# A change to a kernel

A Trainium2 kernel in Tile for eight cores. Each change is traced through the code before it is run; then its result is given, and at the end why.

## The inputs

From the reference program:

~~~python
D_MODEL = 2048
BATCH = 1
SEQ = 256
DEPTH = 1
N_META = 16
D_MIX = 2 * D_MODEL
D_CONV = D_MIX // 2
CONV_GROUPS = 16
SHORT_CONV_W = 3
D_SSM = D_MIX - D_CONV
SSM_HEAD_DIM = 64
SSM_HEADS = D_SSM // SSM_HEAD_DIM
SSM_GROUPS = 8
SSM_HEADS_PER_GROUP = SSM_HEADS // SSM_GROUPS
SSM_STATE = 128
SSM_CONV_W = 4
CHUNK = 128
SSD_FRONT_PAD = CHUNK - N_META
D_XBC = D_SSM + 2 * SSM_GROUPS * SSM_STATE
D_IN_PROJ = 3 * D_CONV + D_SSM + D_XBC + SSM_HEADS
D_FF = 4 * D_MODEL
EPS = 1e-6
DT_MIN = 1e-3
DT_MAX = 1e-1
kernel_name = "hymba_shortconv_ssd_hybrid_layer"
_first_inputs = setup_float32
_narrow_inputs = setup_float32
~~~

The reference program's inputs, by name, type and shape, before any split over the cores:

~~~text
x: bfloat16 [1, 256, 2048]
meta_tokens: bfloat16 [16, 2048]
w_in: bfloat16 [1, 2048, 12320]
short_conv_w: bfloat16 [1, 3, 2048]
conv_norm_g: bfloat16 [1, 2048]
ssm_conv_w: bfloat16 [1, 4, 4096]
ssm_conv_b: bfloat16 [1, 4096]
dt_bias: bfloat16 [1, 32]
a_log: bfloat16 [1, 32]
d_skip: bfloat16 [1, 32]
ssm_norm_g: bfloat16 [1, 2048]
w_out: bfloat16 [1, 4096, 2048]
pre_mix_g: bfloat16 [1, 2048]
post_mix_g: bfloat16 [1, 2048]
pre_mlp_g: bfloat16 [1, 2048]
post_mlp_g: bfloat16 [1, 2048]
w_ff1: bfloat16 [1, 2048, 8192]
w_ff2: bfloat16 [1, 8192, 2048]
~~~

## The kernel

This version passes the check below.

~~~python
import numpy as np
import ml_dtypes
import concourse.bass as bass
from concourse import mybir
BF = mybir.dt.bfloat16
F32 = mybir.dt.float32
ACT = mybir.ActivationFunctionType
OP = mybir.AluOpType
AX = mybir.AxisListType
G8 = [list(range(8))]
EPS = 1e-6
T = 272
M = 16
N = 256
KD = 16
def input_shard_spec():
    c8 = ("core_a", "core_b", "hbm")
    return {
        "short_conv_w": (None, None, c8),
        "conv_norm_g": (None, c8),
        "dt_bias": (None, c8),
        "a_log": (None, c8),
        "d_skip": (None, c8),
        "ssm_norm_g": (None, c8),
        "w_ff1": (None, None, c8),
        "w_ff2": (None, c8, None),
    }
def _consts():
    b = {}
    p = np.arange(128)
    b["ident"] = np.eye(128)
    b["mneg"] = np.where(p[None, :] < p[:, None], -1e30, 0.0)
    b["sel32"] = (p[:, None] % 16 == np.arange(32)[None, :] % 16) * 1.0
    b["cmb"] = ((p[:, None] % 32) == (p[None, :] % 32)) / 2048.0
    s = np.zeros((128, 512))
    sa = np.zeros((128, 64))
    na = np.zeros((128, 4))
    for h in range(4):
        for g in range(3):
            s[32 * g + h, h * 128:(h + 1) * 128] = 1
            sa[32 * g + h, h * 16:(h + 1) * 16] = 1
            na[32 * g + h, h] = -1
    b["selh"] = s
    b["sela"] = sa
    b["nega"] = na
    e = np.zeros((128, 256))
    bm = np.zeros((128, 256))
    for h in range(4):
        e[h, h * 64:(h + 1) * 64] = 1
        bm[h * 16:(h + 1) * 16, h * 64:(h + 1) * 64] = 1
    b["exp64"] = e
    b["bmask"] = bm
    offs, cols, o = {}, [], 0
    for k, v in b.items():
        offs[k] = (o, v.shape[1])
        o += v.shape[1]
        cols.append(v)
    return np.concatenate(cols, 1).astype(ml_dtypes.bfloat16), offs
def kernel(tc, ins, outs):
    nc = tc.nc
    out = outs[0]
    V, S, P, PE, SP = nc.vector, nc.scalar, nc.gpsimd, nc.tensor, nc.sync
    cb_np, cbo = _consts()
    cb_d = nc.inline_tensor(cb_np, "cb")
    NCB = cb_np.shape[1]
    with tc.sbuf_pool(name="w", bufs=1) as wp, \
            tc.sbuf_pool(name="t", bufs=2) as tp, tc.psum_pool(name="pb", bufs=4) as pb, \
            tc.psum_pool(name="ps", bufs=4) as ps:
        def big(name):
            return pb.tile([128, 512], F32, name=name, tag="big")
        def sm(name, dt=F32):
            return ps.tile([128, 512 if dt == F32 else 1024], dt, name=name, tag="sm")
        S.preload_act_table_set("natural_log_exp_and_others")
        pid = nc.partition_id()
        cb = wp.tile([128, NCB - 128], BF, name="cb")
        idt = wp.tile([128, 128], BF, name="idt")
        S.dma_start(out=idt[:], in_=cb_d[:, 0:128])
        def C(k):
            if k == "ident":
                return idt[:, :]
            o, n = cbo[k]
            return cb[:, o - 128:o - 128 + n]
        x_d = ins["x"]
        xn = [tp.tile([128, 2048], BF, name=f"xn{i}", tag="mix") for i in range(2)]
        xmo = wp.tile([64, 2048], BF, name="xmo")
        xm = xmo[0:M, :]
        xo = xmo[32:64, :]
        for i in range(2):
            SP.dma_start(out=xn[i][:], in_=x_d[0, i * 128:(i + 1) * 128, :])
        S.dma_start(out=xm, in_=ins["meta_tokens"][:, :])
        prow = wp.tile([128, 128], BF, name="prow")
        rows = {}
        pos = [0]
        def prows(name, ap, n, q=P):
            rows[name] = pos[0]
            q.dma_start(out=prow[pos[0]:pos[0] + n, :], in_=ap)
            pos[0] += n
        cpv = "(c p) -> c p"
        prows("g0", ins["pre_mix_g"][0, :].rearrange(cpv, p=128), 16, S)
        w_in = ins["w_in"]
        def win_blk(t, c0, n, base, k0=0, k1=KD):
            SP.dma_start(out=t[:, k0:k1, c0:c0 + n],
                         in_=w_in[0, k0 * 128:k1 * 128, bass.ds(pid * n + base, n)].rearrange("(k p) c -> p k c", p=128))
        def wtile(name, n):
            return wp.tile([128, KD, n], BF, name=name)
        w_dt, w_x, w_BC, w_z, w_gc, w_v, w_gb = [wtile(n, c) for n, c in (
            ("w_dt", 4), ("w_x", 256), ("w_BC", 256), ("w_z", 256), ("w_gc", 256), ("w_v", 256), ("w_gb", 256))]
        win_blk(w_dt, 0, 4, 12288)
        for i in range(4):
            win_blk(w_x, 0, 256, 8192, i * 4, i * 4 + 4)
        win_blk(w_BC, 0, 128, 10240)
        win_blk(w_BC, 128, 128, 11264)
        win_blk(w_z, 0, 256, 6144)
        win_blk(w_gc, 0, 256, 2048)
        win_blk(w_v, 0, 256, 4096)
        win_blk(w_gb, 0, 256, 0)
        w_o = wp.tile([128, 4, 2048], BF, name="w_o")
        SP.dma_start(out=w_o[:, 2:4, :], in_=ins["w_out"][0, bass.ds(pid * 256 + 2048, 256), :].rearrange("(k p) c -> p k c", p=128))
        SP.dma_start(out=w_o[:, 0:2, :], in_=ins["w_out"][0, bass.ds(pid * 256, 256), :].rearrange("(k p) c -> p k c", p=128))
        w_1 = wp.tile([128, KD, 1024], BF, name="w_1")
        w1v = ins["w_ff1"][0, :, :].rearrange("(k p) c -> p k c", p=128)
        for i in range(4):
            SP.dma_start(out=w_1[:, i * 4:(i + 1) * 4, :], in_=w1v[:, i * 4:(i + 1) * 4, :])
        w_2 = [wp.tile([128, 2, 2048], BF, name=f"w_2{i}", tag=t) for i, t in enumerate(("w_x", "w_BC", "w_z", "w_23"))]
        w2v = ins["w_ff2"][0, :, :].rearrange("(k p) c -> p k c", p=128)
        for i in range(4):
            SP.dma_start(out=w_2[i][:], in_=w2v[:, i * 2:(i + 1) * 2, :])
        hp = wp.tile([4, 4], BF, name="hp")
        V.memset(hp[:], 0.0)
        for i, k in enumerate(("dt_bias", "a_log", "d_skip")):
            P.dma_start(out=hp[:, i:i + 1], in_=ins[k][0, :].rearrange("(h o) -> h o", o=1))
        P.dma_start(out=cb[:], in_=cb_d[:, 128:NCB])
        cw = ins["ssm_conv_w"]
        cbias = ins["ssm_conv_b"]
        cwr = wp.tile([8, 512], BF, name="cwr")
        V.memset(cwr[:], 0.0)
        for c0, n, base in ((0, 256, 0), (256, 128, 2048), (384, 128, 3072)):
            P.dma_start(out=cwr[0:4, c0:c0 + n], in_=cw[0, :, bass.ds(pid * n + base, n)])
            P.dma_start(out=cwr[4:5, c0:c0 + n], in_=cbias[0:1, bass.ds(pid * n + base, n)])
        prows("cng", ins["conv_norm_g"][0, :].rearrange(cpv, p=128), 2)
        prows("sng", ins["ssm_norm_g"][0, :].rearrange(cpv, p=128), 2)
        prows("scw", ins["short_conv_w"][0, :, :].rearrange("k (c p) -> (k c) p", p=128), 6)
        prows("g1", ins["post_mix_g"][0, :].rearrange(cpv, p=128), 16)
        prows("g2", ins["pre_mlp_g"][0, :].rearrange(cpv, p=128), 16)
        for i in range(2):
            P.dma_start(out=xo[i * 16:(i + 1) * 16, :], in_=x_d[0, bass.ds(pid * 16 + i * 128, 16), :])
        g4 = wp.tile([128, 512], BF, name="g4")
        for j in range(4):
            P.dma_start(out=g4[32 * j:32 * j + 32, :], in_=ins["post_mlp_g"][0:1, j * 512:(j + 1) * 512].broadcast_to([32, 512]))
        eps = wp.tile([128, 1], F32, name="eps")
        V.memset(eps[:], EPS)
        on2k = wp.tile([128, 128], F32, name="on2k")
        V.memset(on2k[:], 1 / 2048)
        on128 = wp.tile([128, 128], BF, name="on128")
        V.memset(on128[:], 1 / 128)
        on1k = wp.tile([128, 128], BF, name="on1k")
        V.memset(on1k[:], 1 / 1024)
        on2048 = wp.tile([128, 128], BF, name="on2048")
        V.memset(on2048[:], 1 / 2048)
        oneb = wp.tile([128, 256], BF, name="oneb")
        V.memset(oneb[:], 1.0)
        one4 = wp.tile([4, T], F32, name="one4")
        V.memset(one4[:], 1.0)
        S3 = wp.tile([128, T], BF, name="S3")
        V.memset(S3[:], 0.0)
        MA = wp.tile([128, 256], BF, name="MA")
        P.memset(MA[:], 0.0)
        XA = wp.tile([128, 256], BF, name="XA")
        P.memset(XA[:], 0.0)
        gcol = wp.tile([128, 16], F32, name="gcol")
        pg = sm("pg", BF)
        PE.transpose(pg[:, 0:16], prow[0:16, :], C("ident")[0:16, 0:16])
        V.tensor_copy(gcol[:], pg[:, 0:16])
        hT = wp.tile([128, KD, T], BF, name="hT")
        ss = wp.tile([128, 4], F32, name="ss")
        for i in range(2):
            for d0 in range(0, 16, 8):
                pt = sm("pt", BF)
                for j in range(8):
                    PE.transpose(pt[:, j * 128:(j + 1) * 128], xn[i][:, (d0 + j) * 128:(d0 + j + 1) * 128], C("ident"))
                V.tensor_tensor(hT[:, d0:d0 + 8, M + i * 128:M + (i + 1) * 128], pt[:, :].rearrange("p (d t) -> p d t", t=128),
                                gcol[:, d0:d0 + 8].unsqueeze(2).broadcast_to([128, 8, 128]), OP.mult)
        pt = sm("pt", BF)
        for d in range(16):
            PE.transpose(pt[:, d * 16:(d + 1) * 16], xm[:, d * 128:(d + 1) * 128], C("ident")[0:M, 0:M])
        V.tensor_tensor(hT[:, :, 0:M], pt[:, 0:256].rearrange("p (d t) -> p d t", t=M), gcol[:].unsqueeze(2).broadcast_to([128, 16, M]), OP.mult)
        pr = sm("pr")
        for i, (src, n, o) in enumerate(((xn[0], 128, M), (xn[1], 128, M + 128), (xm, M, 0))):
            junk = tp.tile([128, 2048], BF, name="junk", tag="rcv")
            S.activation(junk[0:n, :], src[0:n, :], ACT.Square, accum_out=ss[0:n, i:i + 1])
            dg = tp.tile([128, 128], F32, name="dg", tag="dg")
            V.tensor_scalar(dg[0:n, 0:n], C("ident")[0:n, 0:n], ss[0:n, i:i + 1], None, OP.mult)
            PE.matmul(pr[:, o:o + n], on2k[0:n, :], dg[0:n, 0:n], start=True, stop=True)
        rstd = wp.tile([128, T], F32, name="rstd")
        S.activation(rstd[:], pr[:, 0:T], ACT.Ln, bias=eps[:])
        S.activation(rstd[:], rstd[:], ACT.Exp, scale=-0.5)
        rstd2 = wp.tile([128, T], F32, name="rstd2")
        P.tensor_tensor(rstd2[:], rstd[:], rstd[:], OP.mult)
        nrow = pos[0]
        pc = wp.tile([128, 128], F32, name="pc")
        cwc = wp.tile([128, 4, 5], F32, name="cwc")
        pp = sm("pp", BF)
        PE.transpose(pp[:, 0:nrow], prow[0:nrow, :], C("ident")[0:nrow, 0:nrow])
        for i in range(4):
            PE.transpose(pp[:, 128 + i * 8:128 + i * 8 + 8], cwr[:, i * 128:(i + 1) * 128], C("ident")[0:8, 0:8])
        V.tensor_copy(pc[:, 0:nrow], pp[:, 0:nrow])
        V.tensor_scalar(cwc[:], pp[:, 128:160].rearrange("p (a b) -> p a b", b=8)[:, :, 0:5], 0.5, None, OP.mult)
        def col(k, i=0):
            r = rows[k] + i
            return pc[:, r:r + 1]
        pd = sm("pd")
        for c in range(2):
            PE.matmul(pd[:, c:c + 1], C("exp64")[0:4, c * 128:(c + 1) * 128], hp[:, 2:3], start=True, stop=True)
        dcol = wp.tile([128, 2], F32, name="dcol")
        V.tensor_copy(dcol[:], pd[:, 0:2])
        sngh = wp.tile([128, 2], F32, name="sngh")
        V.tensor_scalar(sngh[:], pc[:, rows["sng"]:rows["sng"] + 2], 0.5, None, OP.mult)
        hpf = wp.tile([4, 2], F32, name="hpf")
        V.tensor_copy(hpf[:, 0:1], hp[:, 0:1])
        S.activation(hpf[:, 1:2], hp[:, 1:2], ACT.Exp)
        aneg = wp.tile([4, 1], F32, name="aneg")
        V.tensor_scalar(aneg[:], hpf[:, 1:2], -1.0, None, OP.mult)
        idf = wp.tile([4, 4], F32, name="idf")
        V.tensor_copy(idf[:], C("ident")[0:4, 0:4])
        cmbf = wp.tile([128, 128], F32, name="cmbf")
        P.tensor_copy(cmbf[:], C("cmb"))
        g1b = wp.tile([128, 16, 16], F32, name="g1b")
        P.tensor_copy(g1b[:], pc[:, rows["g1"]:rows["g1"] + 16].unsqueeze(2).broadcast_to([128, 16, 16]))
        g2b = wp.tile([128, 16, 16], F32, name="g2b")
        P.tensor_copy(g2b[:], pc[:, rows["g2"]:rows["g2"] + 16].unsqueeze(2).broadcast_to([128, 16, 16]))
        def proj(name, w, c0, t0, n, m=128):
            p = big(name)
            for k in range(KD):
                PE.matmul(p[0:m, 0:n], w[:, k, c0:c0 + m], hT[:, k, t0:t0 + n], start=(k == 0), stop=(k == KD - 1))
            return p
        pdt = proj("pdt", w_dt, 0, 0, T, m=4)
        u = tp.tile([4, T], F32, name="u", tag="acc")
        V.tensor_tensor(u[:], pdt[0:4, 0:T], rstd[0:4, :], OP.mult)
        ab = tp.tile([4, T], F32, name="ab", tag="se")
        S.activation(ab[:], u[:], ACT.Abs, bias=hpf[:, 0:1])
        S.activation(ab[:], ab[:], ACT.Exp, scale=-1.0)
        lnd = S.activation(ab[:], ab[:], ACT.Ln, bias=1.0)
        with tc.issue_after(lnd.ins):
            pre0 = S.preload_act_table_set("exp_and_others")
        V.tensor_scalar(u[:], u[:], hpf[:, 0:1], 0.0, OP.add, OP.max)
        dcs = wp.tile([4, 2, T], F32, name="dcs")
        V.tensor_tensor(dcs[:, 0, :], u[:], ab[:], OP.add)
        av = tp.tile([4, T], F32, name="av", tag="zr")
        V.tensor_scalar(av[:], dcs[:, 0, :], aneg[:], None, OP.mult)
        V.tensor_tensor_scan(dcs[:, 1, :], one4[:], av[:], 0.0, OP.mult, OP.add)
        V.tensor_copy(S3[0:4, :], dcs[:, 1, :])
        r1 = tp.tile([4, T], F32, name="r1", tag="acc")
        V.tensor_tensor(r1[:], dcs[:, 1, :], S3[0:4, :], OP.subtract)
        md = tp.tile([4, T], BF, name="md", tag="md")
        V.tensor_copy(md[:], r1[:])
        V.tensor_copy(S3[32:36, :], md[:])
        V.tensor_tensor(r1[:], r1[:], md[:], OP.subtract)
        V.tensor_copy(S3[64:68, :], r1[:])
        sA = tp.tile([4, 64], F32, name="sA", tag="sA")
        V.tensor_tensor(sA[:].rearrange("p (a b) -> p a b", b=16), dcs[:, 0, 0:M].unsqueeze(1).broadcast_to([4, 4, M]),
                        C("ident")[0:4, 0:4].unsqueeze(2).broadcast_to([4, 4, M]), OP.mult)
        nA = wp.tile([128, 64], BF, name="nA")
        V.tensor_tensor(nA[:].rearrange("p (a b) -> p a b", b=16), S3[:, 0:M].unsqueeze(1).broadcast_to([128, 4, M]),
                        C("nega").unsqueeze(2).broadcast_to([128, 4, M]), OP.mult)
        ptk = sm("ptk")
        for i in range(2):
            for j in range(2):
                PE.matmul(ptk[:, i * 8 + j * 4:i * 8 + j * 4 + 4], dcs[:, j, M + i * 128:M + (i + 1) * 128], idf[:], start=True, stop=True)
        PE.matmul(ptk[0:64, 16:17], sA[:], one4[:, 0:1], start=True, stop=True)
        tk = wp.tile([128, 2, 2, 4], F32, name="tk")
        V.tensor_copy(tk[:, :, 0, :], ptk[:, 0:16].rearrange("p (a b c) -> p a b c", a=2, b=2)[:, :, 0, :])
        V.tensor_scalar(tk[:, :, 1, :], ptk[:, 0:16].rearrange("p (a b c) -> p a b c", a=2, b=2)[:, :, 1, :], -1.0, None, OP.mult)
        dtA = wp.tile([64, 1], F32, name="dtA")
        V.tensor_copy(dtA[:], ptk[0:64, 16:17])
        dA = wp.tile([64, 256], BF, name="dA")
        dB = wp.tile([128, 4, 256], BF, name="dB")
        dC = wp.tile([128, 4, 128], BF, name="dC")
        def after_pre0(f):
            with tc.issue_after(pre0.ins):
                return f()
        pu = sm("puA")
        PE.matmul(pu[0:64, 0:256], C("sela"), S3[:, M:T], start=True, stop=False)
        PE.matmul(pu[0:64, 0:256], nA[:], oneb[:], start=False, stop=True)
        after_pre0(lambda: S.activation(dA[:], pu[0:64, 0:256], ACT.Exp))
        for hh in range(2):
            pu = sm("puB")
            for j in range(2):
                h = hh * 2 + j
                PE.matmul(pu[:, j * 256:j * 256 + 128], C("ident"), C("mneg"), start=True, stop=False)
                PE.matmul(pu[:, j * 256:j * 256 + 128], C("selh")[:, h * 128:(h + 1) * 128], S3[:, M:M + 128], start=False, stop=True)
                PE.matmul(pu[:, j * 256 + 128:j * 256 + 256], C("selh")[:, h * 128:(h + 1) * 128], S3[:, M + 128:T], start=True, stop=True)
                after_pre0(lambda: S.activation(dB[:, h, :], pu[:, j * 256:(j + 1) * 256], ACT.Exp, bias=tk[:, 0, 1, h:h + 1]))
        pu = sm("puC")
        for h in range(4):
            PE.matmul(pu[:, h * 128:(h + 1) * 128], C("ident"), C("mneg"), start=True, stop=False)
            PE.matmul(pu[:, h * 128:(h + 1) * 128], C("selh")[:, h * 128:(h + 1) * 128], S3[:, M + 128:T], start=False, stop=True)
            after_pre0(lambda: S.activation(dC[:, h, :], pu[:, h * 128:(h + 1) * 128], ACT.Exp, bias=tk[:, 1, 1, h:h + 1]))
        def ssm_in(name, w, c0, i):
            p = proj("p_" + name, w, c0, 0, T)
            pre = tp.tile([128, 3 + T], BF, name="pre", tag="pre")
            P.memset(pre[:, 0:3], 0.0)
            V.tensor_tensor(pre[:, 3:3 + T], p[:, 0:T], rstd[:], OP.mult)
            acc = tp.tile([128, T], F32, name="acc", tag="acc")
            V.tensor_scalar(acc[:], pre[:, 3:3 + T], cwc[:, i, 3:4], cwc[:, i, 4:5], OP.mult, OP.add)
            for k in range(3):
                V.scalar_tensor_tensor(acc[:], pre[:, k:k + T], cwc[:, i, k:k + 1], acc[:], OP.mult, OP.add)
            th = tp.tile([128, T], BF, name="th", tag="th")
            after_pre0(lambda: S.activation(th[:], acc[:], ACT.Tanh))
            o = wp.tile([128, T], BF, name=name)
            V.scalar_tensor_tensor(o[:], th[:], 1.0, acc[:], OP.add, OP.mult)
            return o
        xs = [ssm_in("xs0", w_x, 0, 0), ssm_in("xs1", w_x, 128, 1)]
        Bs = ssm_in("Bs", w_BC, 0, 2)
        Cs = ssm_in("Cs", w_BC, 128, 3)
        xT = [wp.tile([128, 256], BF, name=f"xT{i}") for i in range(2)]
        px = sm("px", BF)
        for c in range(2):
            for i in range(2):
                PE.transpose(px[:, i * 256 + c * 128:i * 256 + c * 128 + 128], xs[c][:, M + i * 128:M + (i + 1) * 128], C("ident"))
            xr = tp.tile([128, 4, M], BF, name="xr", tag="xr")
            P.tensor_copy(xr[:], xs[c][:, 0:M].unsqueeze(1).broadcast_to([128, 4, M]))
            PE.transpose(px[0:64, 512 + c * 128:640 + c * 128], xr[:].rearrange("p a b -> p (a b)"), C("ident"))
        for i in range(2):
            V.tensor_tensor(xT[i][:].rearrange("p (h q) -> p h q", h=4), px[:, i * 256:(i + 1) * 256].rearrange("p (h q) -> p h q", h=4),
                            tk[:, i, 0, :].unsqueeze(2).broadcast_to([128, 4, 64]), OP.mult)
        V.tensor_tensor(XA[0:64, :], px[0:64, 512:768], C("bmask")[0:64, :], OP.mult)
        Br = wp.tile([128, 4, M], BF, name="Br")
        P.tensor_copy(Br[:], Bs[:, 0:M].unsqueeze(1).broadcast_to([128, 4, M]))
        pAB = sm("pAB")
        PE.matmul(pAB[0:64, 0:256], Br[:].rearrange("p a b -> p (a b)"), Cs[:, M:T], start=True, stop=True)
        PE.matmul(pAB[:, 256:512], Bs[:, M:M + 128], Cs[:, M:T], start=True, stop=True)
        pC = sm("pC")
        PE.matmul(pC[:, 0:128], Bs[:, M + 128:T], Cs[:, M + 128:T], start=True, stop=True)
        V.scalar_tensor_tensor(MA[0:64, :], dA[:], dtA[:], pAB[0:64, 0:256], OP.mult, OP.mult)
        cbB = wp.tile([128, 256], BF, name="cbB")
        S.copy(cbB[:], pAB[:, 256:512])
        cbC = wp.tile([128, 128], BF, name="cbC")
        S.copy(cbC[:], pC[:, 0:128])
        V.tensor_tensor(dB[:], dB[:], cbB[:].unsqueeze(1).broadcast_to([128, 4, 256]), OP.mult)
        V.tensor_tensor(dC[:], dC[:], cbC[:].unsqueeze(1).broadcast_to([128, 4, 128]), OP.mult)
        sz = []
        for c in range(2):
            p = proj("p_z", w_z, c * 128, M, N)
            zr = tp.tile([128, N], F32, name="zr", tag="zr")
            V.tensor_tensor(zr[:], p[:, 0:N], rstd[:, M:T], OP.mult)
            th = tp.tile([128, T], BF, name="th", tag="th")
            lt = after_pre0(lambda: S.activation(th[:, 0:N], zr[:], ACT.Tanh, scale=0.5))
            o = wp.tile([128, N], BF, name=f"sz{c}")
            V.scalar_tensor_tensor(o[:], th[:, 0:N], 1.0, zr[:], OP.add, OP.mult)
            sz.append(o)
        with tc.issue_after(lt.ins):
            pre1 = S.preload_act_table_set("natural_log_exp_and_others")
        yT = [wp.tile([128, N], BF, name=f"yT{i}") for i in range(4)]
        yz = []
        sq = []
        for c in range(2):
            py = sm("py")
            for j in range(2):
                h = c * 2 + j
                o = py[j * 64:(j + 1) * 64, :]
                PE.matmul(o[:, 0:256], XA[:, h * 64:(h + 1) * 64], MA[:], start=True, stop=False)
                PE.matmul(o[:, 128:256], xT[1][:, h * 64:(h + 1) * 64], dC[:, h, :], start=False, stop=False)
                PE.matmul(o[:, 0:256], xT[0][:, h * 64:(h + 1) * 64], dB[:, h, :], start=False, stop=True)
            y = wp.tile([128, N], F32, name=f"yz{c}")
            V.scalar_tensor_tensor(y[:], xs[c][:, M:T], dcol[:, c:c + 1], py[:, 0:N], OP.mult, OP.add)
            V.tensor_tensor(y[:], y[:], sz[c][:], OP.mult)
            q = wp.tile([128, N], BF, name=f"sq{c}")
            S.activation(q[:], y[:], ACT.Square)
            yz.append(y)
            sq.append(q)
        def rs(name, p, n):
            r = tp.tile([128, N], F32, name=name, tag="rs")
            with tc.issue_after(pre1.ins):
                S.activation(r[:, 0:n], p[:, 0:n], ACT.Ln, bias=eps[:])
                S.activation(r[:, 0:n], r[:, 0:n], ACT.Exp, scale=-0.5)
            return r
        pn = sm("pn")
        for c in range(2):
            PE.matmul(pn[:, 0:N], on1k[:], sq[c][:], start=(c == 0), stop=(c == 1))
        r = rs("r_ssm", pn, N)
        for c in range(2):
            V.scalar_tensor_tensor(yT[2 + c][:], yz[c][:], sngh[:, c:c + 1], r[:, 0:N], OP.mult, OP.mult)
        gcv = [wp.tile([128, N + 2], F32, name=f"gcv{c}") for c in range(2)]
        def conv_half(hf):
            t0 = M - 2 if hf == 0 else M + 128
            n = 130 if hf == 0 else 128
            g0 = t0 - (M - 2)
            for c in range(2):
                p = proj("p_gc", w_gc, c * 128, t0, n)
                g = tp.tile([128, 130], F32, name="gct", tag="gct")
                V.tensor_tensor(g[:, 0:n], p[:, 0:n], rstd2[:, t0:t0 + n], OP.mult)
                p = proj("p_v", w_v, c * 128, t0, n)
                V.tensor_tensor(gcv[c][:, g0:g0 + n], p[:, 0:n], g[:, 0:n], OP.mult)
                acc = tp.tile([128, 128], F32, name="cacc", tag="cacc")
                b = hf * 128
                V.tensor_scalar(acc[:], gcv[c][:, b + 2:b + 130], col("scw", 4 + c), None, OP.mult)
                for k in range(2):
                    V.scalar_tensor_tensor(acc[:], gcv[c][:, b + k:b + k + 128], col("scw", 2 * k + c), acc[:], OP.mult, OP.add)
                V.tensor_tensor(acc[:], acc[:], rstd[:, M + b:M + b + 128], OP.mult)
                p = proj("p_gb", w_gb, c * 128, M + b, 128)
                y = tp.tile([128, 128], F32, name="yc", tag="yc")
                V.tensor_tensor(y[:], p[:, 0:128], acc[:], OP.mult)
                q = tp.tile([128, 128], BF, name="qc", tag="qc")
                S.activation(q[:], y[:], ACT.Square)
                pn = sm("pnc")
                PE.matmul(pn[:, 0:128], on128[:], q[:], start=True, stop=True)
                r = rs("r_c", pn, 128)
                V.scalar_tensor_tensor(yT[c][:, b:b + 128], y[:], col("cng", c), r[:, 0:128], OP.mult, OP.mult)
        def evac(i, dst, src):
            if i % 2:
                S.copy(dst, src)
            else:
                V.tensor_copy(dst, src)
        def rows_out(name, lhs, w, ks):
            mix = tp.tile([128, 2048], BF, name=name, tag="mix")
            for fb in range(4):
                p = big("po")
                for i, k in enumerate(ks):
                    PE.matmul(p[:, :], lhs(k), w(k)[:, fb * 512:(fb + 1) * 512], start=(i == 0), stop=(i == len(ks) - 1))
                evac(fb, mix[:, fb * 512:(fb + 1) * 512], p[:, :])
            return mix
        def a2a(name, src):
            rcv = tp.tile([128, 2048], BF, name=name, tag="rcv")
            with tc.collective(replica_groups=G8, shared_outs=[rcv[:]], sems=1) as cc:
                (sem,) = cc.sems
                n = cc.remote_dma_broadcast_einops(rcv[:], src[:], remote_sem=sem, rearrange="R (S a) f -> S (R a) f")
                cc.wait_inc(sem, n, acquire=[rcv[:]])
            return rcv
        def allgather(name, src, f, tag=None):
            dst = wp.tile([128, 8, f], BF, name=name, tag=tag or name)
            with tc.collective(replica_groups=G8, shared_outs=[dst[:]], sems=1) as cc:
                (sem,) = cc.sems
                n = cc.remote_dma_broadcast_einops(dst[:], src[:], remote_sem=sem, repeat="R p f -> S p R f")
                cc.wait_inc(sem, n, acquire=[dst[:]])
            return dst
        xoT = wp.tile([128, 16, 32], BF, name="xoT")
        pxo = sm("pxo", BF)
        for f in range(16):
            PE.transpose(pxo[:, f * 32:(f + 1) * 32], xo[:, f * 128:(f + 1) * 128], C("ident")[32:64, 32:64])
        V.tensor_copy(xoT[:].rearrange("p a b -> p (a b)"), pxo[:, 0:512])
        def bc16(t):
            return t.unsqueeze(1).broadcast_to([128, 16, 16])
        def mid(hf, rcv):
            pm = sm("pm")
            pm3 = pm[:, 0:256].rearrange("p (f t) -> p f t", t=16)
            for f in range(16):
                PE.matmul(pm[:, f * 16:(f + 1) * 16], rcv[:, f * 128:(f + 1) * 128], C("sel32")[:, 0:16], start=True, stop=True)
            q = wp.tile([128, 256], BF, name=f"mq{hf}")
            S.activation(q[:], pm[:, 0:256], ACT.Square)
            mg = wp.tile([128, 16, 16], F32, name=f"mg{hf}")
            V.tensor_tensor(mg[:], pm3, g1b[:], OP.mult)
            pq = sm("pq")
            PE.matmul(pq[:, 0:256], on2048[:], q[:], start=True, stop=True)
            s16 = wp.tile([128, 16], F32, name=f"s16{hf}")
            V.tensor_reduce(s16[:], pq[:, 0:256].rearrange("p (f t) -> p t f", t=16), AX.X, OP.add)
            S.activation(s16[:], s16[:], ACT.Ln, bias=eps[:])
            S.activation(s16[:], s16[:], ACT.Exp, scale=-0.5)
            h2 = wp.tile([128, 16, 16], F32, name=f"h2{hf}")
            V.tensor_tensor(h2[:], mg[:], bc16(s16[:]), OP.mult)
            V.tensor_tensor(h2[:], h2[:], xoT[:, :, hf * 16:(hf + 1) * 16], OP.add)
            hg = wp.tile([128, 256], BF, name=f"hg{hf}")
            V.tensor_tensor(hg[:].rearrange("p (f t) -> p f t", t=16), h2[:], g2b[:], OP.mult)
            return h2, hg
        def post_mid(hf, h2):
            h2d = wp.tile([128, 16, 2, 16], BF, name=f"h2d{hf}")
            for i in range(2):
                P.tensor_copy(h2d[:, :, i, :], h2[:])
            pn = sm("ph2", BF)
            for f in range(16):
                j, i = f // 4, f % 4
                PE.transpose(pn[32 * j:32 * j + 32, i * 128:(i + 1) * 128], h2d[:, f, :, :].rearrange("p a b -> p (a b)"), C("ident"), tile_position=(0, 32 * j))
            h2n = wp.tile([128, 512], BF, name=f"h2n{hf}")
            V.tensor_copy(h2n[:], pn[:, 0:512])
            jk = tp.tile([128, 512], BF, name="jk", tag="jk")
            sc = wp.tile([128, 4], F32, name=f"sc{hf}")
            S.activation(jk[:], h2n[:], ACT.Square, accum_out=sc[:, 0:1])
            pv = sm("pv")
            PE.matmul(pv[:, 0:1], cmbf[:], sc[:, 0:1], start=True, stop=True)
            V.tensor_scalar(sc[:, 1:2], pv[:, 0:1], EPS, None, OP.add)
            V.reciprocal(sc[:, 2:3], sc[:, 1:2])
            V.tensor_tensor(sc[:, 3:4], sc[:, 2:3], sc[:, 2:3], OP.mult)
            return h2n, sc
        def ffn(hf, hga):
            hid = wp.tile([128, 8, 128], BF, name=f"hid{hf}", tag=("w_gb", "w_v")[hf])
            for mm in range(2):
                p = big("p1")
                for m in range(4):
                    for k in range(KD):
                        PE.matmul(p[:, m * 128:(m + 1) * 128], w_1[:, k, (mm * 4 + m) * 128:(mm * 4 + m + 1) * 128],
                                  hga[:, :, k * 16:(k + 1) * 16], start=(k == 0), stop=(k == KD - 1))
                rl = tp.tile([128, 512], BF, name="rl", tag="rl")
                S.activation(rl[:], p[:, :], ACT.Relu)
                V.tensor_tensor(hid[:, mm * 4:(mm + 1) * 4, :].rearrange("p a b -> p (a b)"), rl[:], rl[:], OP.mult)
            return rows_out(f"ff{hf}", lambda k: hid[:, k, :], lambda k: w_2[k // 2][:, k % 2, :], list(range(8)))
        def fin(hf, rcv, h2n, sc):
            pf = sm("pf")
            for j in range(4):
                PE.matmul(pf[32 * j:32 * j + 32, :], C("sel32"), rcv[:, j * 512:(j + 1) * 512], start=True, stop=True, tile_position=(0, 32 * j))
            st = wp.tile([128, 4], F32, name=f"st{hf}")
            jk = tp.tile([128, 512], BF, name="jk", tag="jk")
            S.activation(jk[:], pf[:, :], ACT.Square, accum_out=st[:, 0:1])
            fg = wp.tile([128, 512], F32, name=f"fg{hf}", tag=("dA", "dB")[hf])
            V.tensor_tensor(fg[:], pf[:, :], g4[:], OP.mult)
            pv = sm("pv2")
            PE.matmul(pv[:, 0:1], cmbf[:], st[:, 0:1], start=True, stop=True)
            S.activation(st[:, 1:2], pv[:, 0:1], ACT.Ln, scale=sc[:, 3:4], bias=eps[:])
            S.activation(st[:, 2:3], st[:, 1:2], ACT.Exp, scale=-0.5)
            V.tensor_tensor(st[:, 3:4], st[:, 2:3], sc[:, 2:3], OP.mult)
            o = wp.tile([128, 512], BF, name=f"o{hf}")
            V.scalar_tensor_tensor(o[:], fg[:], st[:, 3:4], h2n[:], OP.mult, OP.add)
            e = allgather(f"e{hf}", o, 512, ("hT", "w_gc")[hf])
            for j in range(4):
                SP.dma_start(
                    out=out[0, hf * 128:(hf + 1) * 128, j * 512:(j + 1) * 512].rearrange("(r a) f -> a r f", a=16),
                    in_=e[32 * j:32 * j + 16, :, :])
        conv_half(0)
        mix0 = rows_out("mix0", lambda k: yT[k][:, 0:128], lambda k: w_o[:, k, :], [2, 3, 0, 1])
        r0 = a2a("r0", mix0)
        h20, hg0 = mid(0, r0)
        hga0 = allgather("hga0", hg0, 256)
        conv_half(1)
        mix1 = rows_out("mix1", lambda k: yT[k][:, 128:256], lambda k: w_o[:, k, :], [2, 3, 0, 1])
        r1 = a2a("r1", mix1)
        h21, hg1 = mid(1, r1)
        hga1 = allgather("hga1", hg1, 256, "xmo")
        p0 = post_mid(0, h20)
        p1 = post_mid(1, h21)
        f0 = ffn(0, hga0)
        q0 = a2a("q0", f0)
        fin(0, q0, *p0)
        f1 = ffn(1, hga1)
        q1 = a2a("q1", f1)
        fin(1, q1, *p1)
~~~

## The check

Each version is built for the chip and then run in the instruction-level simulator with its race detector on. The run must end, and the outputs must be finite and agree with the reference within bounds. A version can fail by a data race, a semaphore race, a deadlock, NaN or inf, wrong values, a read of memory that it has not written, or a refusal by the build. The simulator fills memory that was never written with NaN and refuses most reads of bytes that still belong to an earlier tile. Tile gives a tile its slot at its first write; tiles of one tag take their slots in the order in which the code first writes them, while other ready work may be reordered; a deadlock over slots is found when the kernel is built.

## Change 1, to the kernel above

~~~diff
--- before.py
+++ after.py
@@ -43,6 +43,7 @@
     b["selh"] = s
     b["sela"] = sa
     b["nega"] = na
+    b["g4"] = (p[:, None] % 32 == np.arange(4)[None, :]) * 1.0
     e = np.zeros((128, 256))
     bm = np.zeros((128, 256))
     for h in range(4):
@@ -83,34 +84,56 @@
         x_d = ins["x"]
         xn = [tp.tile([128, 2048], BF, name=f"xn{i}", tag="mix") for i in range(2)]
         xmo = wp.tile([64, 2048], BF, name="xmo")
-        xm = xmo[0:M, :]
-        xo = xmo[32:64, :]
-        for i in range(2):
-            SP.dma_start(out=xn[i][:], in_=x_d[0, i * 128:(i + 1) * 128, :])
+        xm = xmo[32:48, :]
+        xo = xmo[0:32, :]
+        cpv = "(c p) -> c p"
+        g0r = wp.tile([16, 128], BF, name="g0r")
         S.dma_start(out=xm, in_=ins["meta_tokens"][:, :])
+        S.dma_start(out=g0r[:], in_=ins["pre_mix_g"][0, :].rearrange(cpv, p=128))
+        for hc in range(2):
+            for i in range(2):
+                SP.dma_start(out=xn[i][:, hc * 1024:(hc + 1) * 1024], in_=x_d[0, i * 128:(i + 1) * 128, hc * 1024:(hc + 1) * 1024])
+        hp = wp.tile([4, 4], BF, name="hp")
+        V.memset(hp[:], 0.0)
+        for i, k in enumerate(("dt_bias", "a_log", "d_skip")):
+            S.dma_start(out=hp[:, i:i + 1], in_=ins[k][0, :].rearrange("(h o) -> h o", o=1))
         prow = wp.tile([128, 128], BF, name="prow")
         rows = {}
         pos = [0]
-        def prows(name, ap, n, q=P):
+        def prows(name, ap, n, q=SP):
             rows[name] = pos[0]
             q.dma_start(out=prow[pos[0]:pos[0] + n, :], in_=ap)
             pos[0] += n
-        cpv = "(c p) -> c p"
-        prows("g0", ins["pre_mix_g"][0, :].rearrange(cpv, p=128), 16, S)
         w_in = ins["w_in"]
-        def win_blk(t, c0, n, base, k0=0, k1=KD):
-            SP.dma_start(out=t[:, k0:k1, c0:c0 + n],
-                         in_=w_in[0, k0 * 128:k1 * 128, bass.ds(pid * n + base, n)].rearrange("(k p) c -> p k c", p=128))
+        def win_blk(t, c0, n, base, k0=0, k1=KD, q=SP):
+            q.dma_start(out=t[:, k0:k1, c0:c0 + n],
+                        in_=w_in[0, k0 * 128:k1 * 128, bass.ds(pid * n + base, n)].rearrange("(k p) c -> p k c", p=128))
         def wtile(name, n):
             return wp.tile([128, KD, n], BF, name=name)
         w_dt, w_x, w_BC, w_z, w_gc, w_v, w_gb = [wtile(n, c) for n, c in (
-            ("w_dt", 4), ("w_x", 256), ("w_BC", 256), ("w_z", 256), ("w_gc", 256), ("w_v", 256), ("w_gb", 256))]
+            ("w_dt", 32), ("w_x", 256), ("w_BC", 256), ("w_z", 256), ("w_gc", 256), ("w_v", 256), ("w_gb", 256))]
+        V.memset(w_dt[:], 0.0)
+        cw = ins["ssm_conv_w"]
+        cbias = ins["ssm_conv_b"]
+        cwr = wp.tile([8, 512], BF, name="cwr")
+        V.memset(cwr[:], 0.0)
+        for c0, n, base in ((0, 256, 0), (256, 128, 2048), (384, 128, 3072)):
+            P.dma_start(out=cwr[0:4, c0:c0 + n], in_=cw[0, :, bass.ds(pid * n + base, n)])
+            P.dma_start(out=cwr[4:5, c0:c0 + n], in_=cbias[0:1, bass.ds(pid * n + base, n)])
+        P.dma_start(out=cb[:], in_=cb_d[:, 128:NCB])
+        win_blk(w_x, 0, 256, 8192, 0, 4)
+        win_blk(w_x, 0, 256, 8192, 4, 8)
+        win_blk(w_x, 0, 256, 8192, 8, 12)
+        win_blk(w_x, 0, 256, 8192, 12, 16)
         win_blk(w_dt, 0, 4, 12288)
-        for i in range(4):
-            win_blk(w_x, 0, 256, 8192, i * 4, i * 4 + 4)
         win_blk(w_BC, 0, 128, 10240)
+        prows("sng", ins["ssm_norm_g"][0, :].rearrange(cpv, p=128), 2)
         win_blk(w_BC, 128, 128, 11264)
+        prows("cng", ins["conv_norm_g"][0, :].rearrange(cpv, p=128), 2)
+        prows("scw", ins["short_conv_w"][0, :, :].rearrange("k (c p) -> (k c) p", p=128), 6)
         win_blk(w_z, 0, 256, 6144)
+        prows("g1", ins["post_mix_g"][0, :].rearrange(cpv, p=128), 16)
+        prows("g2", ins["pre_mlp_g"][0, :].rearrange(cpv, p=128), 16)
         win_blk(w_gc, 0, 256, 2048)
         win_blk(w_v, 0, 256, 4096)
         win_blk(w_gb, 0, 256, 0)
@@ -123,30 +146,13 @@
             SP.dma_start(out=w_1[:, i * 4:(i + 1) * 4, :], in_=w1v[:, i * 4:(i + 1) * 4, :])
         w_2 = [wp.tile([128, 2, 2048], BF, name=f"w_2{i}", tag=t) for i, t in enumerate(("w_x", "w_BC", "w_z", "w_23"))]
         w2v = ins["w_ff2"][0, :, :].rearrange("(k p) c -> p k c", p=128)
+        g4 = wp.tile([128, 512], BF, name="g4")
+        for i in range(2):
+            SP.dma_start(out=xo[i * 16:(i + 1) * 16, :], in_=x_d[0, bass.ds(pid * 16 + i * 128, 16), :])
+        for j in range(4):
+            SP.dma_start(out=g4[32 * j:32 * j + 32, :], in_=ins["post_mlp_g"][0:1, j * 512:(j + 1) * 512].broadcast_to([32, 512]))
         for i in range(4):
             SP.dma_start(out=w_2[i][:], in_=w2v[:, i * 2:(i + 1) * 2, :])
-        hp = wp.tile([4, 4], BF, name="hp")
-        V.memset(hp[:], 0.0)
-        for i, k in enumerate(("dt_bias", "a_log", "d_skip")):
-            P.dma_start(out=hp[:, i:i + 1], in_=ins[k][0, :].rearrange("(h o) -> h o", o=1))
-        P.dma_start(out=cb[:], in_=cb_d[:, 128:NCB])
-        cw = ins["ssm_conv_w"]
-        cbias = ins["ssm_conv_b"]
-        cwr = wp.tile([8, 512], BF, name="cwr")
-        V.memset(cwr[:], 0.0)
-        for c0, n, base in ((0, 256, 0), (256, 128, 2048), (384, 128, 3072)):
-            P.dma_start(out=cwr[0:4, c0:c0 + n], in_=cw[0, :, bass.ds(pid * n + base, n)])
-            P.dma_start(out=cwr[4:5, c0:c0 + n], in_=cbias[0:1, bass.ds(pid * n + base, n)])
-        prows("cng", ins["conv_norm_g"][0, :].rearrange(cpv, p=128), 2)
-        prows("sng", ins["ssm_norm_g"][0, :].rearrange(cpv, p=128), 2)
-        prows("scw", ins["short_conv_w"][0, :, :].rearrange("k (c p) -> (k c) p", p=128), 6)
-        prows("g1", ins["post_mix_g"][0, :].rearrange(cpv, p=128), 16)
-        prows("g2", ins["pre_mlp_g"][0, :].rearrange(cpv, p=128), 16)
-        for i in range(2):
-            P.dma_start(out=xo[i * 16:(i + 1) * 16, :], in_=x_d[0, bass.ds(pid * 16 + i * 128, 16), :])
-        g4 = wp.tile([128, 512], BF, name="g4")
-        for j in range(4):
-            P.dma_start(out=g4[32 * j:32 * j + 32, :], in_=ins["post_mlp_g"][0:1, j * 512:(j + 1) * 512].broadcast_to([32, 512]))
         eps = wp.tile([128, 1], F32, name="eps")
         V.memset(eps[:], EPS)
         on2k = wp.tile([128, 128], F32, name="on2k")
@@ -169,52 +175,62 @@
         P.memset(XA[:], 0.0)
         gcol = wp.tile([128, 16], F32, name="gcol")
         pg = sm("pg", BF)
-        PE.transpose(pg[:, 0:16], prow[0:16, :], C("ident")[0:16, 0:16])
+        PE.transpose(pg[:, 0:16], g0r[:], C("ident")[0:16, 0:16])
         V.tensor_copy(gcol[:], pg[:, 0:16])
         hT = wp.tile([128, KD, T], BF, name="hT")
-        ss = wp.tile([128, 4], F32, name="ss")
-        for i in range(2):
-            for d0 in range(0, 16, 8):
-                pt = sm("pt", BF)
-                for j in range(8):
-                    PE.transpose(pt[:, j * 128:(j + 1) * 128], xn[i][:, (d0 + j) * 128:(d0 + j + 1) * 128], C("ident"))
-                V.tensor_tensor(hT[:, d0:d0 + 8, M + i * 128:M + (i + 1) * 128], pt[:, :].rearrange("p (d t) -> p d t", t=128),
-                                gcol[:, d0:d0 + 8].unsqueeze(2).broadcast_to([128, 8, 128]), OP.mult)
+        ss = wp.tile([128, 8], F32, name="ss")
+        def xpose(i, d0):
+            pt = sm("pt", BF)
+            for j in range(8):
+                PE.transpose(pt[:, j * 128:(j + 1) * 128], xn[i][:, (d0 + j) * 128:(d0 + j + 1) * 128], C("ident"))
+            V.tensor_tensor(hT[:, d0:d0 + 8, M + i * 128:M + (i + 1) * 128], pt[:, :].rearrange("p (d t) -> p d t", t=128),
+                            gcol[:, d0:d0 + 8].unsqueeze(2).broadcast_to([128, 8, 128]), OP.mult)
+        def sqsum(i, hc):
+            junk = tp.tile([128, 1024], BF, name="junk", tag="rcv")
+            S.activation(junk[:], xn[i][:, hc * 1024:(hc + 1) * 1024], ACT.Square, accum_out=ss[:, 2 * i + hc:2 * i + hc + 1])
+        xpose(0, 0)
+        xpose(1, 0)
         pt = sm("pt", BF)
         for d in range(16):
-            PE.transpose(pt[:, d * 16:(d + 1) * 16], xm[:, d * 128:(d + 1) * 128], C("ident")[0:M, 0:M])
+            PE.transpose(pt[:, d * 16:(d + 1) * 16], xm[:, d * 128:(d + 1) * 128], C("ident")[32:48, 32:48])
         V.tensor_tensor(hT[:, :, 0:M], pt[:, 0:256].rearrange("p (d t) -> p d t", t=M), gcol[:].unsqueeze(2).broadcast_to([128, 16, M]), OP.mult)
-        pr = sm("pr")
-        for i, (src, n, o) in enumerate(((xn[0], 128, M), (xn[1], 128, M + 128), (xm, M, 0))):
-            junk = tp.tile([128, 2048], BF, name="junk", tag="rcv")
-            S.activation(junk[0:n, :], src[0:n, :], ACT.Square, accum_out=ss[0:n, i:i + 1])
-            dg = tp.tile([128, 128], F32, name="dg", tag="dg")
-            V.tensor_scalar(dg[0:n, 0:n], C("ident")[0:n, 0:n], ss[0:n, i:i + 1], None, OP.mult)
-            PE.matmul(pr[:, o:o + n], on2k[0:n, :], dg[0:n, 0:n], start=True, stop=True)
+        xpose(0, 8)
+        xpose(1, 8)
+        for hc in range(2):
+            for i in range(2):
+                sqsum(i, hc)
+        jkm = wp.tile([48, 2048], F32, name="jkm", tag="w_23")
+        P.tensor_tensor(jkm[32:48, :], xm, xm, OP.mult)
+        V.tensor_reduce(ss[32:48, 4:5], jkm[32:48, :], AX.X, OP.add)
         rstd = wp.tile([128, T], F32, name="rstd")
-        S.activation(rstd[:], pr[:, 0:T], ACT.Ln, bias=eps[:])
-        S.activation(rstd[:], rstd[:], ACT.Exp, scale=-0.5)
         rstd2 = wp.tile([128, T], F32, name="rstd2")
-        P.tensor_tensor(rstd2[:], rstd[:], rstd[:], OP.mult)
-        nrow = pos[0]
-        pc = wp.tile([128, 128], F32, name="pc")
-        cwc = wp.tile([128, 4, 5], F32, name="cwc")
-        pp = sm("pp", BF)
-        PE.transpose(pp[:, 0:nrow], prow[0:nrow, :], C("ident")[0:nrow, 0:nrow])
-        for i in range(4):
-            PE.transpose(pp[:, 128 + i * 8:128 + i * 8 + 8], cwr[:, i * 128:(i + 1) * 128], C("ident")[0:8, 0:8])
-        V.tensor_copy(pc[:, 0:nrow], pp[:, 0:nrow])
-        V.tensor_scalar(cwc[:], pp[:, 128:160].rearrange("p (a b) -> p a b", b=8)[:, :, 0:5], 0.5, None, OP.mult)
-        def col(k, i=0):
-            r = rows[k] + i
-            return pc[:, r:r + 1]
+        def rstd_bcast():
+            pr = sm("pr")
+            for o, n, b, cs in ((0, M, 32, (4,)), (M, 128, 0, (0, 1)), (M + 128, 128, 0, (2, 3))):
+                for z, c in enumerate(cs):
+                    dg = tp.tile([128, 128], F32, name="dg", tag="dg")
+                    V.tensor_scalar(dg[b:b + n, 0:n], C("ident")[b:b + n, b:b + n], ss[b:b + n, c:c + 1], None, OP.mult)
+                    PE.matmul(pr[:, o:o + n], on2k[b:b + n, :], dg[b:b + n, 0:n], start=(z == 0), stop=(z == len(cs) - 1))
+            S.activation(rstd[:], pr[:, 0:T], ACT.Ln, bias=eps[:])
+            S.activation(rstd[:], rstd[:], ACT.Exp, scale=-0.5)
+            P.tensor_tensor(rstd2[:], rstd[:], rstd[:], OP.mult)
+        def proj(name, w, c0, t0, n, m=128):
+            p = big(name)
+            for k in range(KD):
+                PE.matmul(p[0:m, 0:n], w[:, k, c0:c0 + m], hT[:, k, t0:t0 + n], start=(k == 0), stop=(k == KD - 1))
+            return p
+        p_x0 = proj("p_xs0", w_x, 0, 0, T)
+        pdt = big("pdt")
+        for r in range(4):
+            for j in range(4):
+                PE.matmul(pdt[32 * j:32 * j + 32, 0:T], w_dt[:, 4 * r + j, :], hT[:, 4 * r + j, :], start=(r == 0), stop=(r == 3),
+                          tile_position=(0, 32 * j))
+        rstd_bcast()
         pd = sm("pd")
         for c in range(2):
             PE.matmul(pd[:, c:c + 1], C("exp64")[0:4, c * 128:(c + 1) * 128], hp[:, 2:3], start=True, stop=True)
         dcol = wp.tile([128, 2], F32, name="dcol")
         V.tensor_copy(dcol[:], pd[:, 0:2])
-        sngh = wp.tile([128, 2], F32, name="sngh")
-        V.tensor_scalar(sngh[:], pc[:, rows["sng"]:rows["sng"] + 2], 0.5, None, OP.mult)
         hpf = wp.tile([4, 2], F32, name="hpf")
         V.tensor_copy(hpf[:, 0:1], hp[:, 0:1])
         S.activation(hpf[:, 1:2], hp[:, 1:2], ACT.Exp)
@@ -222,20 +238,37 @@
         V.tensor_scalar(aneg[:], hpf[:, 1:2], -1.0, None, OP.mult)
         idf = wp.tile([4, 4], F32, name="idf")
         V.tensor_copy(idf[:], C("ident")[0:4, 0:4])
-        cmbf = wp.tile([128, 128], F32, name="cmbf")
-        P.tensor_copy(cmbf[:], C("cmb"))
-        g1b = wp.tile([128, 16, 16], F32, name="g1b")
-        P.tensor_copy(g1b[:], pc[:, rows["g1"]:rows["g1"] + 16].unsqueeze(2).broadcast_to([128, 16, 16]))
-        g2b = wp.tile([128, 16, 16], F32, name="g2b")
-        P.tensor_copy(g2b[:], pc[:, rows["g2"]:rows["g2"] + 16].unsqueeze(2).broadcast_to([128, 16, 16]))
-        def proj(name, w, c0, t0, n, m=128):
-            p = big(name)
-            for k in range(KD):
-                PE.matmul(p[0:m, 0:n], w[:, k, c0:c0 + m], hT[:, k, t0:t0 + n], start=(k == 0), stop=(k == KD - 1))
-            return p
-        pdt = proj("pdt", w_dt, 0, 0, T, m=4)
+        g4f = wp.tile([128, 4], F32, name="g4f")
+        V.tensor_copy(g4f[:], C("g4"))
+        u4 = wp.tile([128, T], F32, name="u4")
+        V.tensor_tensor(u4[:], pdt[:, 0:T], rstd[:], OP.mult)
+        cwc = wp.tile([128, 4, 5], F32, name="cwc")
+        pcw = sm("pcw", BF)
+        for i in range(4):
+            PE.transpose(pcw[:, i * 8:i * 8 + 8], cwr[:, i * 128:(i + 1) * 128], C("ident")[0:8, 0:8])
+        V.tensor_scalar(cwc[:], pcw[:, 0:32].rearrange("p (a b) -> p a b", b=8)[:, :, 0:5], 0.5, None, OP.mult)
+        pre0 = None
+        def ssm_a(p, i):
+            pre = tp.tile([128, 3 + T], BF, name="pre", tag="pre")
+            P.memset(pre[:, 0:3], 0.0)
+            V.tensor_tensor(pre[:, 3:3 + T], p[:, 0:T], rstd[:], OP.mult)
+            acc = tp.tile([128, T], F32, name="acc", tag="cva")
+            V.tensor_scalar(acc[:], pre[:, 3:3 + T], cwc[:, i, 3:4], cwc[:, i, 4:5], OP.mult, OP.add)
+            for k in range(3):
+                V.scalar_tensor_tensor(acc[:], pre[:, k:k + T], cwc[:, i, k:k + 1], acc[:], OP.mult, OP.add)
+            return acc
+        def ssm_b(name, acc):
+            th = tp.tile([128, T], BF, name="th", tag="th")
+            after_pre0(lambda: S.activation(th[:], acc[:], ACT.Tanh))
+            o = wp.tile([128, T], BF, name=name)
+            V.scalar_tensor_tensor(o[:], th[:], 1.0, acc[:], OP.add, OP.mult)
+            return o
+        p_x1 = proj("p_xs1", w_x, 128, 0, T)
+        pdr = sm("pdr")
+        PE.matmul(pdr[0:4, 0:T], g4f[:], u4[:], start=True, stop=True)
+        a_x0 = ssm_a(p_x0, 0)
         u = tp.tile([4, T], F32, name="u", tag="acc")
-        V.tensor_tensor(u[:], pdt[0:4, 0:T], rstd[0:4, :], OP.mult)
+        V.tensor_copy(u[:], pdr[0:4, 0:T])
         ab = tp.tile([4, T], F32, name="ab", tag="se")
         S.activation(ab[:], u[:], ACT.Abs, bias=hpf[:, 0:1])
         S.activation(ab[:], ab[:], ACT.Exp, scale=-1.0)
@@ -256,6 +289,10 @@
         V.tensor_copy(S3[32:36, :], md[:])
         V.tensor_tensor(r1[:], r1[:], md[:], OP.subtract)
         V.tensor_copy(S3[64:68, :], r1[:])
+        def after_pre0(f):
+            with tc.issue_after(pre0.ins):
+                return f()
+        p_B = proj("p_B", w_BC, 0, 0, T)
         sA = tp.tile([4, 64], F32, name="sA", tag="sA")
         V.tensor_tensor(sA[:].rearrange("p (a b) -> p a b", b=16), dcs[:, 0, 0:M].unsqueeze(1).broadcast_to([4, 4, M]),
                         C("ident")[0:4, 0:4].unsqueeze(2).broadcast_to([4, 4, M]), OP.mult)
@@ -275,9 +312,6 @@
         dA = wp.tile([64, 256], BF, name="dA")
         dB = wp.tile([128, 4, 256], BF, name="dB")
         dC = wp.tile([128, 4, 128], BF, name="dC")
-        def after_pre0(f):
-            with tc.issue_after(pre0.ins):
-                return f()
         pu = sm("puA")
         PE.matmul(pu[0:64, 0:256], C("sela"), S3[:, M:T], start=True, stop=False)
         PE.matmul(pu[0:64, 0:256], nA[:], oneb[:], start=False, stop=True)
@@ -295,23 +329,12 @@
             PE.matmul(pu[:, h * 128:(h + 1) * 128], C("ident"), C("mneg"), start=True, stop=False)
             PE.matmul(pu[:, h * 128:(h + 1) * 128], C("selh")[:, h * 128:(h + 1) * 128], S3[:, M + 128:T], start=False, stop=True)
             after_pre0(lambda: S.activation(dC[:, h, :], pu[:, h * 128:(h + 1) * 128], ACT.Exp, bias=tk[:, 1, 1, h:h + 1]))
-        def ssm_in(name, w, c0, i):
-            p = proj("p_" + name, w, c0, 0, T)
-            pre = tp.tile([128, 3 + T], BF, name="pre", tag="pre")
-            P.memset(pre[:, 0:3], 0.0)
-            V.tensor_tensor(pre[:, 3:3 + T], p[:, 0:T], rstd[:], OP.mult)
-            acc = tp.tile([128, T], F32, name="acc", tag="acc")
-            V.tensor_scalar(acc[:], pre[:, 3:3 + T], cwc[:, i, 3:4], cwc[:, i, 4:5], OP.mult, OP.add)
-            for k in range(3):
-                V.scalar_tensor_tensor(acc[:], pre[:, k:k + T], cwc[:, i, k:k + 1], acc[:], OP.mult, OP.add)
-            th = tp.tile([128, T], BF, name="th", tag="th")
-            after_pre0(lambda: S.activation(th[:], acc[:], ACT.Tanh))
-            o = wp.tile([128, T], BF, name=name)
-            V.scalar_tensor_tensor(o[:], th[:], 1.0, acc[:], OP.add, OP.mult)
-            return o
-        xs = [ssm_in("xs0", w_x, 0, 0), ssm_in("xs1", w_x, 128, 1)]
-        Bs = ssm_in("Bs", w_BC, 0, 2)
-        Cs = ssm_in("Cs", w_BC, 128, 3)
+        xs0 = ssm_b("xs0", a_x0)
+        xs = [xs0, ssm_b("xs1", ssm_a(p_x1, 1))]
+        p_C = proj("p_C", w_BC, 128, 0, T)
+        Bs = ssm_b("Bs", ssm_a(p_B, 2))
+        Cs = ssm_b("Cs", ssm_a(p_C, 3))
+        p_z = [proj("p_z", w_z, c * 128, M, N) for c in range(2)]
         xT = [wp.tile([128, 256], BF, name=f"xT{i}") for i in range(2)]
         px = sm("px", BF)
         for c in range(2):
@@ -340,7 +363,7 @@
         V.tensor_tensor(dC[:], dC[:], cbC[:].unsqueeze(1).broadcast_to([128, 4, 128]), OP.mult)
         sz = []
         for c in range(2):
-            p = proj("p_z", w_z, c * 128, M, N)
+            p = p_z[c]
             zr = tp.tile([128, N], F32, name="zr", tag="zr")
             V.tensor_tensor(zr[:], p[:, 0:N], rstd[:, M:T], OP.mult)
             th = tp.tile([128, T], BF, name="th", tag="th")
@@ -350,6 +373,22 @@
             sz.append(o)
         with tc.issue_after(lt.ins):
             pre1 = S.preload_act_table_set("natural_log_exp_and_others")
+        nrow = pos[0]
+        pc = wp.tile([128, 128], F32, name="pc")
+        pp = sm("pp", BF)
+        PE.transpose(pp[:, 0:nrow], prow[0:nrow, :], C("ident")[0:nrow, 0:nrow])
+        V.tensor_copy(pc[:, 0:nrow], pp[:, 0:nrow])
+        def col(k, i=0):
+            r = rows[k] + i
+            return pc[:, r:r + 1]
+        sngh = wp.tile([128, 2], F32, name="sngh")
+        V.tensor_scalar(sngh[:], pc[:, rows["sng"]:rows["sng"] + 2], 0.5, None, OP.mult)
+        cmbf = wp.tile([128, 128], F32, name="cmbf")
+        P.tensor_copy(cmbf[:], C("cmb"))
+        g1b = wp.tile([128, 16, 16], F32, name="g1b")
+        P.tensor_copy(g1b[:], pc[:, rows["g1"]:rows["g1"] + 16].unsqueeze(2).broadcast_to([128, 16, 16]))
+        g2b = wp.tile([128, 16, 16], F32, name="g2b")
+        P.tensor_copy(g2b[:], pc[:, rows["g2"]:rows["g2"] + 16].unsqueeze(2).broadcast_to([128, 16, 16]))
         yT = [wp.tile([128, N], BF, name=f"yT{i}") for i in range(4)]
         yz = []
         sq = []
@@ -436,7 +475,7 @@
         xoT = wp.tile([128, 16, 32], BF, name="xoT")
         pxo = sm("pxo", BF)
         for f in range(16):
-            PE.transpose(pxo[:, f * 32:(f + 1) * 32], xo[:, f * 128:(f + 1) * 128], C("ident")[32:64, 32:64])
+            PE.transpose(pxo[:, f * 32:(f + 1) * 32], xo[:, f * 128:(f + 1) * 128], C("ident")[0:32, 0:32])
         V.tensor_copy(xoT[:].rearrange("p a b -> p (a b)"), pxo[:, 0:512])
         def bc16(t):
             return t.unsqueeze(1).broadcast_to([128, 16, 16])
~~~

### Trace

1. Hunks in order.
- `_consts` gains `g4`, [128, 4], placed before `exp64`.
- `xm` moves to partitions 32 to 47 of `xmo`, `xo` to 0 to 31. The pre-mix gain goes into its own `g0r`, `xn` loads split into halves, and `hp` loads move to the S queue.
- `w_dt` grows to 32 columns with a memset. `cwr`, `cb` and the `prows` loads move.
- `xo` and `g4` loads move to SP, ahead of the `w_2` DMAs.
- Transposes and squares are restructured. `ss` becomes 8 wide, `junk` 1024 wide, and a new `jkm` takes tag `w_23`.
- `rstd_bcast`, `proj`, `p_x0` and a four-column-tile `pdt` appear. `pc` and its dependents move later.
- `u4`, `g4f`, `pdr`, `ssm_a`, `ssm_b` and tag `cva` replace `ssm_in`. `p_B`, `p_C` and `p_z` are issued earlier.
- The `xo` transpose uses `ident[0:32, 0:32]`.

2. Constants: is each offset still right? `C(k)` reads `cbo[k]`, which is filled from `b.items()`, and `NCB` comes from the array. `ident` stays first, so `o - 128` holds. In `g4`, row p has a one at column p % 32 when that is below 4. `g4f` therefore sums rows h, 32+h, 64+h and 96+h into h. That sum is the one four column tiles need.

3. `xmo`: are the moved partitions consistent? `xm = xmo[32:48, :]` is transposed against `C("ident")[32:48, 32:48]`, a 16 by 16 identity on the same partitions. `xo = xmo[0:32, :]` pairs with `ident[0:32, 0:32]`. Its two DMAs write partitions 0 to 15 and 16 to 31. Both starts are multiples of 32, and each byte read has a writer.

4. `prow`: with `g0` gone, the rows are sng 0 to 1, cng 2 to 3, scw 4 to 9, g1 10 to 25 and g2 26 to 41. `nrow` is 42 when it is read, after all the `prows` calls. `pc` is defined before `sngh`, `g1b` and every `col` call. The names agree.

5. `w_dt`: columns 4 to 31 come from `V.memset(w_dt[:], 0.0)`, and columns 0 to 3 from the DMA traced after it. The overlap orders memset before DMA. The matmul for r=0, j=0 uses k=0 into partitions 0 to 31; r=1, j=2 uses k=6 into 64 to 95; r=3, j=3 uses k=15 into 96 to 127. All sixteen k are covered. Could the four open groups clear each other's bits? The Trainium skill's PSUM page puts the zero region at bank by quadrant, and each j owns one quadrant, so each `start=(r == 0)` clears only its own.

6. `pr`: three column ranges of one bank are written in sequence. Columns 0 to 15 take one K=16 matmul from partition 32. Columns 16 to 143 take two matmuls, `ss` columns 0 and 1; columns 144 to 271 take columns 2 and 3. A later `start` clears bits but not finished data, and no earlier group is still open. On partitions 32 to 47 `ss[:, 4]` is written by the `tensor_reduce`. The other columns come from `sqsum`, with 2i+hc giving 0, 2, 1, 3.

7. `after_pre0` is defined below `ssm_b`, but it is a closure of `kernel` looked up at call time. The first `ssm_b` call follows both its definition and the assignment of `pre0`. `ssm_a` uses only `cwc` and `rstd`, which exist by then.

8. PSUM tag `big`, four slots: `p_x0`, `pdt`, `p_x1`, `p_B`. `p_C` is fifth and needs one of the four released; `p_x0`'s reader is in `ssm_a(p_x0, 0)`. The two `p_z` tiles need two more released; `pdt` and `p_x1` are read for `u4` and in `ssm_a(p_x1, 1)`. None of those readers needs the later tile. Tag `cva` has two slots; the third `acc` waits on the first, released once `ssm_b("xs0", a_x0)` is done. No cycle here.

9. Tag `w_23`, in pool `w` with `bufs=1`, so one slot. Who writes first? `w_2` is built with tags `("w_x", "w_BC", "w_z", "w_23")`, so `w_2[3]` carries `w_23`. Its first write is the i=3 trip of `SP.dma_start(out=w_2[i][:], in_=w2v[:, i * 2:(i + 1) * 2, :])`. That loop stands before `eps`, hence before all the transposes. The second tile is `jkm = wp.tile([48, 2048], F32, name="jkm", tag="w_23")`, first written by `P.tensor_tensor(jkm[32:48, :], xm, xm, OP.mult)`, further down. Sizes match: 2048·4 = 8192 bytes against 2·2048·2 = 8192.

10. Could `jkm` take the slot first, since the SP queue reaches `w_2[3]` late? Tiles of one tag are first written in code order, so `w_2[3]` precedes `jkm`, and the queue delay does not reverse that. `jkm` therefore needs `w_2[3]` released. The release depends on all accessors, and those include `rows_out(f"ff{hf}", ..., lambda k: w_2[k // 2][:, k % 2, :], list(range(8)))` at k = 6 and 7 for hf = 0 and 1.

11. Do those accessors depend on `jkm`? `V.tensor_reduce(ss[32:48, 4:5], jkm[32:48, :], AX.X, OP.add)` feeds `dg` in the first trip of `rstd_bcast`, then `pr`, then `rstd`. `rstd` feeds `u4`, every `ssm_a`, `zr` and `conv_half`, then `yT`, `mix0`, `mid`, `hga0` and finally `ffn`. So `ffn` waits on `jkm`, `jkm` waits on the slot, and the slot waits on `ffn`. The cycle closes on every schedule. There is also an SP side: `w_2[0]` waits for `w_x`, whose readers are the projections into `p_x0` and `p_x1`, but the slot cycle stands without it.

12. Remaining places. The contrast with `w_2[0]` on `w_x` is instructive: there the earlier tile's readers need nothing from the later tile, so that sharing resolves. `P.tensor_tensor` on `xm` touches SBUF only, which GpSimd may access. `pdr` is a K=128 fp32 matmul with M=4. SBUF growth is about 896 for `w_dt`, 1088 for `u4`, 2176 for `cva` and a few hundred bytes more; step 9 shows `jkm` adds nothing. No operand looks refused.

13. Weighing: the arithmetic, partitions and PSUM use hold up. The one fault is certain and belongs to slot allocation, so it is met when the kernel is built, before any simulated value. The forecast is a deadlock over tag `w_23`, between `w_2[3]` and `jkm`.

Verdict before the run: it deadlocks (chance of passing: 4 in 100).

### Result

The version was refused by the build.

~~~text
ValueError: Not enough space for pool "t" with 39.0625 kb per partition, max_allocated=0 in MemoryType.SB. There was 37.25 kb per partition left
Pool allocated at kernel.py:75
~~~

## Trying a fix

Pool "t" needs 39.0625 kb, but 37.25 kb is left: 1856 bytes short. Tag `cva`, [128, T] fp32 with two bufs, takes 2176 bytes of the 39.0625 kb. Pool "w" shrinks the 37.25 kb: `w_dt` grows by 896 bytes, `u4` takes 1088, `g0r` 256, `g4f` a little. The repair must give back 1856 bytes. `w_dt` is dead after `pdt` and `u4` after `pdr`, so `mg0` and `mg1`, 1024 bytes each and written in `mid`, can take their slots: 2048 bytes, and `cva` stays. The slot cycle of steps 9 to 11 on `w_23` lies behind this refusal. `jkm` therefore moves to tag `rcv`; as bf16 it takes 4096 bytes, the size that tag already has.

~~~diff
--- before.py
+++ after.py
@@ -200,5 +200,5 @@
             for i in range(2):
                 sqsum(i, hc)
-        jkm = wp.tile([48, 2048], F32, name="jkm", tag="w_23")
+        jkm = tp.tile([48, 2048], BF, name="jkm", tag="rcv")
         P.tensor_tensor(jkm[32:48, :], xm, xm, OP.mult)
         V.tensor_reduce(ss[32:48, 4:5], jkm[32:48, :], AX.X, OP.add)
@@ -487,5 +487,5 @@
             q = wp.tile([128, 256], BF, name=f"mq{hf}")
             S.activation(q[:], pm[:, 0:256], ACT.Square)
-            mg = wp.tile([128, 16, 16], F32, name=f"mg{hf}")
+            mg = wp.tile([128, 16, 16], F32, name=f"mg{hf}", tag=("w_dt", "u4")[hf])
             V.tensor_tensor(mg[:], pm3, g1b[:], OP.mult)
             pq = sm("pq")
~~~

The shared slots free 2048 bytes against 1856, so pool "t" fits with 192 to spare. Neither `w_dt` nor `u4` has a reader that needs `mg`, and `jkm` waits only on the `junk` squares, so no slot cycle remains. Rounding 2048 squares to bf16 before an fp32 sum moves the meta rows' mean very little. The risk left is a further fault in the moved projections or in `pr` that the refusal hid; a pass is likely. Chance of passing: 80 in 100.

The patched version passed the check.

The pass confirms that the patched version fits, and the message's shortage is cured; it was not run on a chip. The deadlock over `w_23` was never reported and no run kept that sharing in a version that fits, so moving `jkm` is unproven as a separate cure. The patch keeps `cva` and the GpSimd squares. It gives up fp32 for the stored squares, and `mg` now waits for the old users of its slots.

## Why change 1 failed

The deciding rule is the message's: pools "w" and "t" are open together, so what "w" takes is gone before "t" is placed. Padded to 32 bytes, "w" grows by 2,272 and "t" by 2,176, together 4,448. Working back from the message, the earlier kernel had 2,592 bytes to spare, and only that margin protected it.

On a chip. The build refuses this version, so no program exists and nothing reaches a chip.

The trace in hindsight. Step 12 went wrong: "SBUF growth is about 896 for `w_dt`, 1088 for `u4`, 2176 for `cva` and a few hundred bytes more". The three figures are right, but they were never set against the free space, and the step closed with "No operand looks refused".

The printed shapes allowed the sum. Padded, "w" comes to about 174,688 bytes and "t" to 40,000, together 214,688. The Trainium skill's SBUF page gives about 208 KiB usable per partition, 212,992 bytes. The excess was visible before the run; the message implies a limit some 160 bytes lower still.

Step 13 called the `w_23` cycle the one fault, certain and met at the build, and forecast a deadlock. The build refused the version for space instead, so that deadlock was not tested. Steps 9 to 11 still read as a likely second fault.

To carry over. When a change to a nearly full kernel widens tiles or adds tags, add up all SBUF pools that are open together, each tag as its largest tile in padded bytes times the tag's `bufs`, and compare with the roughly 208 KiB usable. A growth figure without the headroom beside it settles nothing.
